# A change to a kernel

A Trainium2 kernel in Tile for eight cores. Each change is traced through the code before it is run; then its result is given, and at the end why.

## The inputs

From the reference program:

~~~python
D_MODEL = 1024
BATCH = 1
SEQ = 512
DEPTH = 2
RET_HEAD_DIM = 128
RET_WIDTH = D_MODEL // 2
RET_HEADS = RET_WIDTH // RET_HEAD_DIM
HGRN_HEAD_DIM = 128
HGRN_WIDTH = D_MODEL - RET_WIDTH
HGRN_HEADS = HGRN_WIDTH // HGRN_HEAD_DIM
MIX_WIDTH = RET_WIDTH + HGRN_WIDTH
IN_WIDTHS = [RET_WIDTH] * 4 + [HGRN_WIDTH] * 5
IN_COLS = sum(IN_WIDTHS)
RET_CHUNK = 128
HGRN_CHUNK = 64
ROPE_BASE = 10000.0
N_EXPERTS = 16
CAPACITY_FACTOR = 2
EXPERT_FF = 1024
NORM_EPS = 1e-6
kernel_name = "hymba_style_retention_hgrn2_expert_choice_encoder"
_drawn_inputs = setup_float32
def setup_float32(seed: int = 0) -> dict:
    key = jax.random.key(0)
    ks = jax.random.split(key, 14)
    f32 = jnp.float32
    x = jax.random.normal(ks[0], (BATCH, SEQ, D_MODEL), f32)
    norm1_g = 1.0 + 0.02 * jax.random.normal(ks[1], (DEPTH, D_MODEL), f32)
    w_in = jax.random.normal(ks[2], (DEPTH, D_MODEL, IN_COLS), f32) * D_MODEL ** -0.5
    ret_norm_g = 1.0 + 0.02 * jax.random.normal(ks[3], (DEPTH, RET_WIDTH), f32)
    hgrn_norm_g = 1.0 + 0.02 * jax.random.normal(ks[4], (DEPTH, HGRN_WIDTH), f32)
    w_out = jax.random.normal(ks[5], (DEPTH, MIX_WIDTH, D_MODEL), f32) * MIX_WIDTH ** -0.5
    lower_bounds = 0.1 * jax.random.normal(ks[6], (DEPTH, HGRN_WIDTH), f32)
    norm2_g = 1.0 + 0.02 * jax.random.normal(ks[7], (DEPTH, D_MODEL), f32)
    w_router = jax.random.normal(ks[8], (DEPTH, D_MODEL, N_EXPERTS), f32) * D_MODEL ** -0.5
    w_gate = jax.random.normal(ks[9], (DEPTH, N_EXPERTS, D_MODEL, EXPERT_FF), f32) * D_MODEL ** -0.5
    w_up = jax.random.normal(ks[10], (DEPTH, N_EXPERTS, D_MODEL, EXPERT_FF), f32) * D_MODEL ** -0.5
    w_down = jax.random.normal(ks[11], (DEPTH, N_EXPERTS, EXPERT_FF, D_MODEL), f32) * EXPERT_FF ** -0.5
    final_norm_g = 1.0 + 0.02 * jax.random.normal(ks[12], (D_MODEL,), f32)
    return {"x": x, "norm1_g": norm1_g, "w_in": w_in, "ret_norm_g": ret_norm_g,
            "hgrn_norm_g": hgrn_norm_g, "w_out": w_out, "lower_bounds": lower_bounds,
            "norm2_g": norm2_g, "w_router": w_router, "w_gate": w_gate, "w_up": w_up,
            "w_down": w_down, "final_norm_g": final_norm_g}
def setup_float32(seed=0):
    import zlib
    import numpy as np
    out = dict(_drawn_inputs(seed))
    spreads = {}
    factors = {'ret_norm_g': 8.966,
     'hgrn_norm_g': 8.664,
     'lower_bounds': 7.022,
     'final_norm_g': 8.324,
     'norm2_g': 4.857}
    for name, (base, spread) in spreads.items():
        noise = np.random.default_rng([zlib.crc32(name.encode()), seed]).standard_normal(out[name].shape)
        drawn = base * np.exp(spread * noise) if base else spread * noise
        out[name] = __import__('jax').numpy.asarray(drawn.astype(out[name].dtype))
    for name, factor in factors.items():
        out[name] = (out[name] * factor).astype(out[name].dtype)
    return out
def setup_inputs():
    return {k: jnp.asarray(v).astype(jnp.bfloat16) for k, v in setup_float32(0).items()}
~~~

## The kernel

This version passes the check below. Parts that the changes do not touch are left out, as marked.

~~~python
import math
import numpy as np
import ml_dtypes
from contextlib import ExitStack
from concourse import mybir
import concourse.bass as bass
BF = mybir.dt.bfloat16
F16 = mybir.dt.float16
F32 = mybir.dt.float32
AF = mybir.ActivationFunctionType
OP = mybir.AluOpType
AX = mybir.AxisListType
SYNC = mybir.DependencyInfo(mybir.DependencyClass.Sync, mybir.DependencyReason.DATA)
G8 = [list(range(8))]
ALL = ("core_a", "core_b", "hbm")
TINY = 2.0 ** -126
def input_shard_spec():
    return {
        "w_gate": (None, ALL, None, None),
        "w_up": (None, ALL, None, None),
        "w_down": (None, ALL, None, None),
    }
def core_tables():
# ... lines 24 to 26 left out
    for c in range(8):
        p, h = c // 2, c % 2
        lg = math.log1p(-(2.0 ** (-5.0 - p)))
        D = np.exp(lg * np.abs(a[:, None] - a[None, :])) * 128.0 ** -0.5
        D = D.reshape(2, 128, 256).transpose(1, 0, 2).reshape(128, 512)
# ... lines 32 to 47 left out
    return np.stack(f).astype(np.float32), np.stack(b).astype(ml_dtypes.bfloat16)
def shared_tables():
    a = np.arange(128)
    s, t = a[:, None], a[None, :]
    u = np.arange(32)[None, :]
    b16 = (s % 32) // 16 == u // 16
    masks = [b16 & (s % 32 <= u), b16 & (s % 32 >= u)]
    pair = (s % 64) == (t % 64)
    cols = np.stack([a % 64, np.full(128, 1 / 128.0), np.full(128, 1e-6)], 1)
    f = np.concatenate([pair, cols] + masks, 1).astype(np.float32)
    b = np.concatenate([s == t, np.ones((128, 64)), (s < t) * TINY], 1).astype(ml_dtypes.bfloat16)
    return f, b
def kernel(tc, ins, outs):
    nc = tc.nc
    V, A, P, T, S = nc.vector, nc.scalar, nc.gpsimd, nc.tensor, nc.sync
    pid = nc.partition_id()
    head = pid // 2
# ... lines 65 to 71 left out
    def gate(dma, after):
        if after is not None:
            tc.add_manual_dep(dma.ins, after.ins.name, SYNC, reason="dma slot")
        return dma
    with tc.sbuf_pool(name="sb", bufs=1) as sb, tc.psum_pool(name="ps", bufs=8) as pp, ExitStack() as stack:
        mp = stack.enter_context(tc.sbuf_pool(name="mix0", bufs=1))
        def ps(name="ps"):
            return pp.tile([128, 512], F32, name=name, tag="ps")
        def load_tables_set(after=None):
            if after is None:
                A.preload_act_table_set("natural_log_exp_and_others")
            else:
                with tc.issue_after(after.ins):
                    A.preload_act_table_set("natural_log_exp_and_others")
        load_tables_set()
        warmB = sb.tile([128, 512], BF, name="warmB")
        warm0 = V.memset(warmB[:], 1.0)
        def warm(n, after):
            q = ps("warm")
            for j in range(n):
                gate(T.matmul(q[:], warmB[:, 0:128], warmB[:], start=True, stop=True), after if j == 0 else None)
        xin = mp.tile([128, 2, 1024], BF, name="xin", tag="big")
        cb = sb.tile([128, 320], BF, name="cb")
        g8 = sb.tile([8, 128], BF, name="g8")
        A.dma_start(out=cb[:], in_=cb_d[:, :])
        for t in range(2):
            S.dma_start(out=xin[:, t, :], in_=ins["x"][0, bass.ds(256 * hf + 128 * t, 128), :])
        A.dma_start(out=g8[:], in_=ins["norm1_g"][0].rearrange("(k p) -> k p", p=128))
        idB, onesB, NL = cb[:, 0:128], cb[:, 128:192], cb[:, 192:320]
        WIN_ORDER = (5, 6, 4, 1, 2, 7, 0, 8, 3)
        def load_win(l, after=None, mid=None, w=None, part=(0, 9)):
            if w is None:
                w = sb.tile([128, 8, 9, 128], BF, name="win", tag="W")
            src = ins["w_in"][l].rearrange("(k p) c -> p k c", p=128)
            for j in range(*part):
                g = WIN_ORDER[j]
                o = head * 128 + g * 512
                if j == 4 and mid is not None:
                    mid()
                gate(S.dma_start(out=w[:, :, j, :], in_=src[:, :, bass.ds(o, 128)]), after)
            return w
        def load_wout(l, y, after=None):
            w = sb.tile([128, 4, 1024], BF, name="wout", tag="W") if (l, y) == (1, 0) else mp.tile([128, 4, 1024], BF, name="wout", tag=f"wout{y}")
            gate(S.dma_start(out=w[:], in_=ins["w_out"][l, 512 * y:512 * y + 512, :].rearrange("(k p) c -> p k c", p=128)), after)
            return w
        KEYS = [(u, e, f) for f in range(2) for u in range(2) for e in range(2)] + [(2, e, f) for f in range(2) for e in range(2)]
        NMS = ("w_gate", "w_up", "w_down")
        wexp = [{}, {}]
        def load_half(l, n, pool, bufs, after, part=(0, 8)):
            u, e, f = KEYS[n]
            if part[0] == 0:
                wexp[l][KEYS[n]] = pool.tile([128, 8, 512], BF, name="wexp", tag="wexp", bufs=bufs)
            ks = slice(*part)
            gate(S.dma_start(out=wexp[l][KEYS[n]][:, ks, :],
                             in_=ins[NMS[u]][l, e].rearrange("(k p) c -> p k c", p=128)[:, ks, f * 512:(f + 1) * 512]), after)
        ccf = sb.tile([128, 1286], F32, name="ccf")
        win = load_win(0, mid=lambda: S.dma_start(out=ccf[:], in_=ccf_d[bass.ds(pid, 1), :, :].rearrange("o p f -> p (o f)")))
        cs = sb.tile([128, 195], F32, name="cs")
        S.dma_start(out=cs[:], in_=cs_d[:, :])
        ccb = sb.tile([48, 386], BF, name="ccb")
        S.dma_start(out=ccb[:], in_=ccb_d[bass.ds(pid, 1), 0:48, :].rearrange("o p f -> p (o f)"))
        cosT, sinT = ccf[:, 0:256], ccf[:, 256:512]
        h1c, h0c, sgn = (ccf[:, 512 + j:513 + j] for j in range(3))
# ... lines 135 to 137 left out
        pairM = cs[:, 0:128]
        iota64, inv128, epsc = cs[:, 128:129], cs[:, 129:130], cs[:, 130:131]
        mA = cs[:, 131:195].rearrange("p (d t) -> p d t", d=2)
        selB = [ccb[:, e * 128:(e + 1) * 128] for e in range(2)]
        selS, sel2 = ccb[:, 256:384], ccb[:, 384:386]
        for n in range(3):
            load_half(0, n, sb, 9, None)
        xb = sb.tile([128, 512], BF, name="xb", tag="xb")
        for c in range(2):
            for z in range(2):
                S.dma_start(out=xb[c * 64 + z * 32:c * 64 + z * 32 + 32, :], in_=ins["x"][0, bass.ds(256 * z + 32 * pid, 32), c * 512:(c + 1) * 512])
        colb = sb.tile([128, 6], BF, name="colb")
        for l in range(2):
            for j, nm in enumerate(("ret_norm_g", "hgrn_norm_g")):
                S.dma_start(out=colb[:, 2 * l + j:2 * l + j + 1], in_=ins[nm][l, bass.ds(head * 128, 128)].rearrange("(p o) -> p o", o=1))
        wrt = sb.tile([128, 2, 8, 16], BF, name="wrt")
        wr = [wrt[:, l] for l in range(2)]
        g2t = sb.tile([128, 2, 512], BF, name="g2t")
        g2 = [g2t[:, l] for l in range(2)]
        g1t = sb.tile([128, 512], BF, name="g1t")
        gft = sb.tile([128, 512], BF, name="gft")
        def load_router():
            S.dma_start(out=wrt[:], in_=ins["w_router"].rearrange("l (k p) c -> p l k c", p=128))
            for c in range(2):
                S.dma_start(out=g2t[c * 64:(c + 1) * 64], in_=ins["norm2_g"][:, c * 512:(c + 1) * 512].partition_broadcast(64))
        def load_late(after):
            for t, src in ((g1t, ins["norm1_g"][1]), (gft, ins["final_norm_g"])):
                for c in range(2):
                    gate(S.dma_start(out=t[c * 64:(c + 1) * 64, :], in_=src[c * 512:(c + 1) * 512].partition_broadcast(64)), after)
            for l in range(2):
                gate(S.dma_start(out=colb[:, 4 + l:5 + l], in_=ins["lower_bounds"][l, bass.ds(head * 128, 128)].rearrange("(p o) -> p o", o=1)), after)
        onesF = sb.tile([128, 256], F32, name="onesF")
        P.memset(onesF[:], 1.0)
        h = sb.tile([128, 512], F32, name="h")
        junk = sb.tile([128, 512], F32, name="junk")
        colf = sb.tile([128, 6], F32, name="colf")
        idF = sb.tile([128, 128], F32, name="idF")
        idH = sb.tile([128, 128], F16, name="idH")
        lb1 = sb.tile([128, 2], F32, name="lb1")
        def rstd_of(acc_ap, n, nparts=128):
            r = sb.tile([128, 1], F32, name="rstd", tag="rstd", bufs=3)
            A.activation(r[:], acc_ap, AF.Ln, scale=1.0 / n, bias=epsc)
            A.activation(r[:], r[:], AF.Exp, scale=-0.5)
            return r
        def norm_scale():
            ss = sb.tile([128, 2], F32, name="ss", tag="ss", bufs=2)
            q = ps()
            for w in range(2):
                A.activation(junk[:, w * 256:(w + 1) * 256], h[:, w * 256:(w + 1) * 256], AF.Square, accum_out=ss[:, w:w + 1])
                T.matmul(q[:, 0:1], pairM, ss[:, w:w + 1], start=(w == 0), stop=(w == 1))
            return rstd_of(q[:, 0:1], 1024)
        HALVES = (slice(0, 256), slice(256, 512))
        def gained(gb, pool, E):
            t = pool.tile([128, 512], F32, name="hg", tag="xf")
            for sl in HALVES:
                E.tensor_tensor(t[:, sl], h[:, sl], gb[:, sl], OP.mult)
            return t
        def transposed(hl, make, dst, after=None):
            for a in range(2):
                for w, sl in enumerate(HALVES):
                    q = pp.tile([128, 2, 128], BF, name="psT", tag="ps")
# ... lines 199 to 207 left out
                if after is not None:
                    after(a)
        def exchange(*parts):
            with tc.collective(replica_groups=G8, shared_outs=[p[0] for p in parts], sems=len(parts)) as c:
                incs = [c.remote_dma_broadcast_einops(dst, src, remote_sem=sem, **kw) for sem, (dst, src, kw) in zip(c.sems, parts)]
                for sem, inc, p in zip(c.sems, incs, parts):
                    c.wait_inc(sem, inc, acquire=[p[0]])
        GATHER = dict(repeat="R p f -> S p R f")
        TO_ALL = dict(rearrange="R p S f -> S p R f")
        for l in range(2):
            if l == 1:
                mp = stack.enter_context(tc.sbuf_pool(name="mix1", bufs=1))
            QK = mp.tile([128, 2, 2, 256], F32, name="QK")
            P.memset(QK[:], 0.0)
            xa = mp.tile([128, 2, 8, 256], BF, name="xa", tag="xa")
            if l == 0:
                r4 = sb.tile([128, 2], F32, name="r4")
                gcol = sb.tile([128, 8], F32, name="gcol")
                epsc0 = sb.tile([128, 1], F32, name="epsc0")
                rowR = mp.tile([128, 256], F32, name="rowR")
                dg = mp.tile([128, 2, 128], F32, name="dg", tag="gz")
                V.memset(epsc0[:], 1e-6)
                warm(8, warm0)
                gp8 = pp.tile([128, 8], BF, name="gp8", tag="ps")
                T.transpose(gp8[:], g8[:], idB[0:8, 0:8])
                V.tensor_copy(gcol[:], gp8[:])
                for t in range(2):
                    q = pp.tile([128, 8, 128], BF, name="psT", tag="ps")
                    for k in range(8):
                        T.transpose(q[:, k, :], xin[:, t, k * 128:(k + 1) * 128], idB)
                    sqj = mp.tile([128, 1024], BF, name="sqj", tag="xA")
                    A.activation(sqj[:], xin[:, t, :], AF.Square, accum_out=r4[:, t:t + 1])
                    xg32 = mp.tile([128, 8, 128], F32, name="xg32", tag=("exs", "post")[t])
# ... lines 241 to 251 left out
            else:
                allT = mp.tile([128, 2, 8, 8, 32], BF, name="allT", tag="allT")
                hl = mp.tile([128, 2, 512], BF, name="hl", tag="xL", bufs=2)
                xT = mp.tile([128, 2, 4, 2, 8, 32], BF, name="xT", tag="big")
                hg = gained(g1t, mp, V)
                r1 = norm_scale()
                xf = mp.tile([128, 512], F32, name="xf", tag="em")
                def make(a, sl):
                    if a == 0:
                        if sl.start == 0:
                            V.tensor_scalar(hl[:, 0, sl], hg[:, sl], r1[:], None, OP.mult)
                        else:
                            A.activation(hl[:, 0, sl], hg[:, sl], AF.Copy, scale=r1[:])
                            V.tensor_scalar(xf[:], hg[:], r1[:], None, OP.mult)
                    else:
                        V.tensor_tensor(hl[:, 1, sl], xf[:, sl], hl[:, 0, sl], OP.subtract)
                def copies(a):
                    x1 = xT[:, a, 0].rearrange("p z k i -> p (z k i)")
                    A.activation(xT[:, a, 1].rearrange("p z k i -> p (z k i)"), x1, AF.Copy)
                    V.tensor_copy(xT[:, a, 2:4].rearrange("p q z k i -> p q (z k i)"), x1.unsqueeze(1).to_broadcast([128, 2, 512]))
                transposed(hl, make, lambda a, j: xT[:, a, 0, :, j:8:4, :].rearrange("p z c i -> p c z i"), copies)
                exchange(*[(allT[:, a].rearrange("p r k i -> p r (k i)"), xT[:, a].rearrange("p q z k i -> p (q z) (k i)"), TO_ALL)
                           for a in range(2)])
                for a in range(2):
                    for s in range(2):
                        src = allT[:, a, 4 * s:4 * s + 4, :, :].rearrange("p r k i -> p k r i")
                        dst = xa[:, a, :, s * 128:(s + 1) * 128].rearrange("p k (r i) -> p k r i", r=4)
                        if a == 0:
                            got = P.tensor_copy(dst, src)
                        else:
                            A.activation(dst, src, AF.Copy)
                for n in range(6):
                    load_half(1, n, sb, 9, got)
                warm(6, added)
                with tc.issue_after(got.ins):
                    P.tensor_copy(colf[:, 4:6], colb[:, 4:6])
                lbm = sb.tile([128, 1], F32, name="lbm")
                lbf = colf[:, 4:6]
                V.tensor_tensor(lbm[:], lbf[:, 0:1], lbf[:, 1:2], OP.max)
                V.tensor_scalar(lbf, lbf, lbm[:], None, OP.subtract)
                A.activation(lbf, lbf, AF.Exp)
                V.tensor_tensor(lbm[:], lbf[:, 0:1], lbf[:, 1:2], OP.add)
# ... lines 294 to 296 left out
            if l == 0:
                V.tensor_copy(idH[:], idB)
            def proj(ps_ap, g, t0, t1):
                n = 0
                for a in range(2):
                    for k in range(8):
                        rhs = xa[:, a, k, :] if l == 0 else allT[:, a, :, k, :]
                        T.matmul(ps_ap, win[:, k, g, :], rhs, start=(n == 0), stop=(n == 15))
                        n += 1
# ... lines 306 to 308 left out
            if l == 0:
# ... lines 310 to 313 left out
                rope_tab = mp.tile([128, 2, 256], F32, name="ropet", tag="xL0")
# ... lines 315 to 319 left out
            def normed(ps_ap, n, nm, tag):
                if l == 1:
                    return ps_ap
                t = mp.tile([128, 256 * n], F32, name=nm, tag=tag)
                V.tensor_tensor(t[:].rearrange("p (n t) -> p n t", n=n), ps_ap.rearrange("p (n t) -> p n t", n=n),
                                rowR[:].unsqueeze(1).to_broadcast([128, n, 256]), OP.mult)
                return t[:]
# ... lines 327 to 329 left out
            zz = mp.tile([128, 3, 768], F32, name="zz", tag="big")
# ... lines 331 to 333 left out
            q2 = mp.tile([128, 256], F32, name="q2", tag="q2")
            def sigmoid_chain(src, sl):
                V.tensor_scalar(z[:, sl], src, -40.0, None, OP.max)
                A.activation(ez[:, sl], z[:, sl], AF.Exp, scale=-1.0)
                A.activation(sg[:, sl], ez[:, sl], AF.Ln, bias=1.0)
# ... lines 339 to 349 left out
            pf = mp.tile([128, 2, 257], F32, name="pf", tag="pf")
# ... lines 351 to 356 left out
            xE = mp.tile([128, 2, 256], F32, name="xE", tag="xE")
            kE = mp.tile([128, 256], F32, name="kE", tag="kE")
            b2 = mp.tile([128, 2], F32, name="b2", tag="b2")
# ... lines 360 to 363 left out
            def rope(dst, src):
                t2 = mp.tile([128, 256], F32, name="t2", tag="t2")
                V.tensor_tensor(t2[0:64, :], src[64:128, :], sinr[64:128, :], OP.mult)
                V.tensor_tensor(t2[64:128, :], src[0:64, :], sinr[0:64, :], OP.mult)
                V.tensor_tensor(dst, src, cosr, OP.mult)
                V.tensor_tensor(dst, dst, t2[:], OP.add)
            kT = mp.tile([128, 256], F32, name="kT", tag="kT")
# ... lines 371 to 376 left out
            for s in range(2):
# ... lines 378 to 384 left out
                v = mp.tile([128, 256], F32, name=f"v{s}", tag=f"v{s}")
# ... lines 386 to 390 left out
            exs = mp.tile([128, 11, 256], F32, name="exs", tag="exs")
# ... lines 392 to 403 left out
            gz = mp.tile([128, 512], F32, name="gz", tag="gz")
            ge = mp.tile([128, 512], F32, name="ge", tag="ge")
            def silu_gate(y):
                sl = slice(256 * y, 256 * y + 256)
                V.tensor_scalar(gz[:, sl], normed(gp[:, sl], 1, "gn", "zq"), -80.0, None, OP.max)
                A.activation(ge[:, sl], gz[:, sl], AF.Exp, scale=-1.0)
                A.activation(ge[:, sl], ge[:, sl], AF.Ln, bias=1.0)
                A.activation(ge[:, sl], ge[:, sl], AF.Exp, scale=-1.0)
                gate(P.tensor_tensor(gz[:, sl], gz[:, sl], ge[:, sl], OP.mult), got_so if y == 1 else None)
            proj(gp[:, 0:256], 7, 0, 256)
            stp = ps("stp")
            for y in range(2):
                for s in range(2):
                    T.matmul(stp[:, y * 128:(y + 1) * 128], kx[:, y * 256 + s * 128:y * 256 + (s + 1) * 128],
                             vt[s][:, y * 128:(y + 1) * 128], start=(s == 0), stop=(s == 1))
            stated = A.activation(sst, stp[:, 0:256], AF.Copy)
            if l == 0:
                load_half(0, 3, sb, 9, stated, (0, 4))
            exchange((sall, sst, GATHER))
            so = mp.tile([128, 256], F32, name="so", tag="t2")
            qT = mp.tile([128, 256], F32, name="qT", tag="qT")
            rope(qT[:], qg[:, 0:256])
            qW = mp.tile([128, 256], F32, name="qW", tag="qW")
            P.tensor_tensor(qW[:], qT[:], wrow, OP.mult)
            xA = mp.tile([128, 2, 256], F32, name="xA", tag="xA")
            x2f = xA[:].rearrange("p d t -> p (d t)")
            V.tensor_tensor(xA[:].rearrange("p d (b u) -> p d b u", u=16),
                            tv.rearrange("p d (b u) -> p d b u", u=16),
                            pf[:, 0:2, 8:257:16].unsqueeze(3).to_broadcast([128, 2, 16, 16]), OP.subtract)
            V.tensor_scalar(x2f, x2f, -42.0, 42.0, OP.max, OP.min)
            ep = mp.tile([128, 2, 256], F32, name="ep", tag="ep")
            em = mp.tile([128, 2, 256], F32, name="em", tag="em")
# ... lines 436 to 448 left out
            S_ = ps("S_")
            for li, L in enumerate((16, 32, 64, 128)):
# ... lines 451 to 453 left out
                x = mp.tile([128, 2, 256], F32, name="xL", tag="xL", bufs=2)
# ... lines 455 to 459 left out
                else:
                    nm = mp.tile([128, 2], F32, name="nm", tag="nm")
# ... lines 462 to 467 left out
                else:
                    qkL = mp.tile([128, 2, 2, 256], F32, name="qkL", tag="qkL", bufs=2)
# ... lines 470 to 478 left out
                if li == 0:
                    for b in range(2):
                        for d in range(2):
                            for g in range(4):
                                c0 = b * 128 + 32 * g
                                T.matmul(S_[32 * g:32 * g + 32, b * 256 + c0:b * 256 + c0 + 32], kt[:, d, c0:c0 + 32], qt[:, d, c0:c0 + 32],
                                         start=(d == 0), stop=(d == 1))
                else:
                    for s0 in range(0, 256, 2 * L):
                        for d in range(2):
                            k0, q0 = s0 + d * L, s0 + (1 - d) * L
                            b = k0 // 128
                            T.matmul(S_[k0 - 128 * b:k0 - 128 * b + L, b * 256 + q0:b * 256 + q0 + L], kt[:, d, k0:k0 + L], qt[:, d, q0:q0 + L],
                                     start=True, stop=True)
            P.tensor_tensor(xE[:, 0, :], xE[:, 0, :], q2[:], OP.mult)
            post = mp.tile([128, 2176], F32, name="post", tag="post")
            sh = post[:, 0:512].rearrange("p (s t) -> p s t", s=2)
            sr = post[:, 512:1024].rearrange("p (s t) -> p s t", s=2)
            m1 = post[:, 1024:1152].rearrange("p (b d t) -> p b d t", d=2, b=2)
            sq = post[:, 1152:1664]
            mx = post[:, 1664:2176].rearrange("p (y t) -> p y t", y=2)
            if l == 0:
                A.activation(colf[:, 0:4], colb[:, 0:4], AF.Copy)
            rp = ps("rp")
            for s in range(2):
                T.matmul(rp[:, s * 256:(s + 1) * 256], kT[:, s * 128:(s + 1) * 128], qT[:], start=True, stop=True)
            V.tensor_tensor(sr, rp[:].rearrange("p (s t) -> p s t", s=2), Dret, OP.mult)
            got_so = P.tensor_copy(so[:], sall[:, bass.ds(2 * head + 1 - hf, 1), :].rearrange("p o f -> p (o f)"))
            V.tensor_tensor(m1, bA[:, 0:128].rearrange("p (b d t) -> p b d t", d=2, b=2),
                            mA.unsqueeze(1).to_broadcast([128, 2, 2, 32]), OP.mult)
            V.tensor_tensor(m1[:, :, 0, :], m1[:, :, 0, :], m1[:, :, 1, :], OP.add)
            for s in range(2):
                A.activation(sh[:, s, :], S_[:, s * 256:(s + 1) * 256], AF.Copy)
            dgn = post[:, 0:768].rearrange("p (b x) -> p b x", b=2)
            for g in range(4):
                rows = slice(32 * g, 32 * g + 32)
                V.tensor_tensor(dgn[rows, :, 32 * g:32 * g + 32], dgn[rows, :, 32 * g:32 * g + 32], m1[rows, :, 0, :], OP.add)
            silu_gate(0)
            proj(gp[:, 256:512], 8, 0, 256)
            if l == 0:
                load_router()
            wout = [load_wout(l, y, stated) for y in (1, 0)][::-1]
            silu_gate(1)
            gain_r, gain_h = colf[:, 2 * l:2 * l + 1], colf[:, 2 * l + 1:2 * l + 2]
            ro = ps("ro")
            for s in range(2):
                T.matmul(ro[:, 0:256], vt[s][:, 0:128], sr[:, s, :], start=(s == 0), stop=False)
            T.matmul(ro[:, 0:256], so[:, 0:128], qW[:], start=False, stop=True)
            ho = ps("ho")
            for s in range(2):
                T.matmul(ho[:, 0:256], vt[s][:, 128:256], sh[:, s, :], start=(s == 0), stop=False)
            A.activation(sq[:, 0:256], ro[:, 0:256], AF.Square)
            msq = ps("msq")
            T.matmul(msq[:, 0:256], onesF[:, 0:128], sq[:, 0:256], start=True, stop=True)
            T.matmul(ho[:, 0:256], so[:, 128:256], xE[:, 0, :], start=False, stop=True)
            rr = mp.tile([128, 256], F32, name="rr", tag="em")
            A.activation(rr[:], msq[:, 0:256], AF.Ln, scale=1.0 / 128, bias=epsc)
            A.activation(rr[:], rr[:], AF.Exp, scale=-0.5)
            V.scalar_tensor_tensor(mx[:, 0, :], ro[:, 0:256], gain_r, gz[:, 256:512], OP.mult, OP.mult)
            A.activation(sq[:, 256:512], ho[:, 0:256], AF.Square)
            msh = ps("msh")
            T.matmul(msh[:, 0:256], onesF[:, 0:128], sq[:, 256:512], start=True, stop=True)
            V.tensor_tensor(mx[:, 0, :], mx[:, 0, :], rr[:], OP.mult)
            V.scalar_tensor_tensor(mx[:, 1, :], ho[:, 0:256], gain_h, gz[:, 0:256], OP.mult, OP.mult)
            exb = mp.tile([128, 2304], F32, name="exb", tag="big")
            ab32, rb32 = exb[:, 0:768].rearrange("p (r f) -> p r f", r=8), exb[:, 768:1536].rearrange("p (r f) -> p r f", r=8)
            ab, rb = ab32.bitcast(BF), rb32.bitcast(BF)
            mr = exb[:, 1536:2048].bitcast(BF).rearrange("p (q m z i) -> p q m z i", q=4, m=4, z=2)
            mrs = exb[:, 2048:2304].rearrange("p (r i) -> p r i", r=8)
            A.activation(ab32[:, :, 64:96], msh[:, 0:256].rearrange("p (r i) -> p r i", r=8), AF.Copy)
            for y in (0, 1):
                mq = mx[:, y, :].rearrange("p (r i) -> p r i", r=8)
                hi = ab[:, :, 64 * y:64 * y + 32]
                A.activation(hi, mq, AF.Copy)
                if y == 0:
                    warm(16, None)
                packed = V.tensor_tensor(ab[:, :, 64 * y + 32:64 * y + 64], mq, hi, OP.subtract)
            exchange((rb32, ab32, TO_ALL))
            rv = rb[:, :, 0:128].rearrange("p (q z) (m i) -> p z q m i", z=2, m=4)
            mixed = V.tensor_copy(mr[:, :, :, 0, :], rv[:, 0])
            A.activation(mr[:, :, :, 1, :], rv[:, 1], AF.Copy)
            P.tensor_copy(mrs, rb32[:, :, 64:96])
            op = [ps("op0"), ps("op1")]
            for y in (1, 0):
                n = 0
                for q4 in range(4):
                    for a in range(2):
                        for c in range(2):
                            T.matmul(op[y][c * 64:(c + 1) * 64, :], mr[:, q4, 2 * y + a, :, :].rearrange("p z i -> p (z i)"),
                                     wout[y][:, q4, c * 512:(c + 1) * 512], start=(n == 0), stop=(n == 7))
                        n += 1
                if y == 1:
                    sp = ps("sp")
                    for c in range(2):
                        for q4 in range(4):
                            T.matmul(sp[c * 64:(c + 1) * 64, 0:1], mrs[:, 2 * q4:2 * q4 + 2, :].rearrange("p z i -> p (z i)"), inv128,
                                     start=(q4 == 0), stop=(q4 == 3))
                    rh = rstd_of(sp[:, 0:1], 512)
                    V.scalar_tensor_tensor(h[:], op[1][:], rh[:], (xb if l == 0 else h)[:], OP.mult, OP.add)
            V.tensor_tensor(h[:], h[:], op[0][:], OP.add)
            if l == 0:
                load_half(0, 3, sb, 9, mixed, (4, 8))
            for n in range(4, 7) if l == 0 else range(6, 9):
                load_half(l, n, sb, 9, mixed)
            stack.pop_all().close()
            with tc.sbuf_pool(name=f"moe{l}", bufs=1) as mo:
                hl2 = mo.tile([128, 2, 512], BF, name="hl2", tag="hl")
                xT2 = mo.tile([128, 2, 8, 64], BF, name="xT2", tag="xT")
                x16 = mo.tile([128, 512], F16, name="x16", tag="x16")
                xh = gained(g2[l], mo, P)
                def make2(a, sl):
                    if a == 0:
                        V.tensor_tensor(hl2[:, 0, sl], h[:, sl], g2[l][:, sl], OP.mult)
                    else:
                        V.tensor_tensor(hl2[:, 1, sl], xh[:, sl], hl2[:, 0, sl], OP.subtract)
                transposed(hl2, make2, lambda a, j: xT2[:, a, j:8:4, :].rearrange("p c (z i) -> p c z i", z=2))
                r2 = norm_scale()
                V.tensor_scalar(x16[:], xh[:], r2[:], None, OP.mult)
                xg = mo.tile([128, 8, 512], F16, name="xg", tag="xg")
# ... lines 598 to 603 left out
                af = mo.tile([64, 16], F32, name="af", tag="af")
                a3 = mo.tile([64, 3, 16], BF, name="a3", tag="a3")
                am = mo.tile([64, 2], F32, name="am", tag="am")
                top = V.reduce_max(am[:, 0:1], lg[0:64, 0:16], AX.X, negate=True)
                warm(5, top)
                V.tensor_scalar(am[:, 0:1], am[:, 0:1], r2[0:64, :], None, OP.mult)
                A.activation(af[:], lg[0:64, 0:16], AF.Exp, bias=am[:, 0:1], scale=r2[0:64, :], accum_out=am[:, 1:2])
                V.reciprocal(am[:, 1:2], am[:, 1:2])
                V.tensor_scalar(a3[:, 0, :], af[:], am[:, 1:2], None, OP.mult)
                V.scalar_tensor_tensor(af[:], af[:], am[:, 1:2], a3[:, 0, :], OP.mult, OP.subtract)
                V.tensor_copy(a3[:, 1, :], af[:])
                V.tensor_tensor(a3[:, 2, :], af[:], a3[:, 1, :], OP.subtract)
                afp = pp.tile([48, 64], BF, name="afp", tag="ps")
                T.transpose(afp[:], a3[:].rearrange("p a e -> p (a e)"), idB[0:64, 0:64])
                warm(3, None)
                aTm = mo.tile([48, 64], BF, name="aTm", tag="aTm")
                V.tensor_copy(aTm[:], afp[:])
                aT = mo.tile([48, 8, 64], BF, name="aT", tag="aT")
                exchange((aT[:], aTm[:], GATHER), (xg[:], x16[:], GATHER))
                aN = mo.tile([48, 512], BF, name="aN", tag="aN")
                seen = V.tensor_copy(aN[:].rearrange("p (z r i) -> p z r i", z=2, r=8), aT[:].rearrange("p r (z i) -> p z r i", z=2))
                if l == 0:
                    for n in range(7, 9):
                        load_half(l, n, sb, 9, seen)
                for n in range(9, 12):
                    load_half(l, n, mo, 3, seen)
                if l == 0:
                    load_late(seen)
                    win = load_win(1, seen, part=(0, 7))
                aR = aN[:]
                cp = ps("cp")
                for j in range(4):
                    T.matmul(cp[:, 2 * j:2 * j + 2], aN[:, 128 * j:128 * j + 128], sel2, start=True, stop=True)
                ac = mo.tile([128, 8], F32, name="ac", tag="ac")
                V.tensor_copy(ac[:], cp[:, 0:8])
                arp, arS = [], []
                for e in range(2):
                    ar = ps("ar")
                    T.matmul(ar[:], selB[e], aR, start=True, stop=True)
                    a_s = mo.tile([128, 512], F32, name="arS", tag="arS", bufs=2)
                    A.activation(a_s[:], ar[:], AF.Copy)
                    arp.append(ar)
                    arS.append(a_s)
                aes = ps("aes")
                T.matmul(aes[:], selS, aR, start=True, stop=True)
                rk = ps("rk")
                for j in range(4):
                    cms = []
                    for e in range(2):
                        cm = mo.tile([128, 512], BF, name="cm", tag="cm", bufs=6)
# ... lines 654 to 656 left out
                        R = P if (e, j) in ((0, 3), (1, 3), (1, 0)) else V
# ... lines 658 to 666 left out
                PT = mo.tile([128, 512], BF, name="PT", tag="PT")
                warm(2, cmp_)
                V.tensor_scalar(PT[:], rk[:], iota64, None, OP.is_equal)
                pd = [pp.tile([128, 4, 128], BF, name="pd", tag="ps") for _ in range(2)]
                PTd = mo.tile([128, 8, 2, 64], BF, name="PTd", tag="hl")
# ... lines 672 to 677 left out
                Pm = mo.tile([128, 8, 128], BF, name="Pm", tag="xf")
                A.activation(Pm[:, 0:4, :], pd[0][:], AF.Copy)
                V.tensor_copy(Pm[:, 4:8, :], pd[1][:])
                gt = mo.tile([128, 1], F32, name="gt", tag="gt")
                xe = mo.tile([128, 8, 128], F16, name="xe", tag="xe")
# ... lines 683 to 691 left out
                hid = mo.tile([128, 1024], F16, name="hid", tag="hid")
                hT = mo.tile([128, 8, 128], F16, name="hT", tag="hT")
                def gate_up(f, between=None):
                    gu = [ps("gpx"), ps("upx")]
                    for u in range(2):
                        if u == 1 and between is not None:
                            between()
                        for k in range(8):
                            for e in range(2):
                                T.matmul(gu[u][e * 64:(e + 1) * 64, :], xe[:, k, e * 64:(e + 1) * 64],
                                         wexp[l][u, e, f][:, k, :], start=(k == 0), stop=(k == 7))
                    s_ = A.activation(junk[:], gu[0][:], AF.Silu)
                    V.tensor_tensor(hid[:, f * 512:(f + 1) * 512], junk[:], gu[1][:], OP.mult)
                    return s_
                def turn(f):
                    hp = pp.tile([128, 4, 128], F16, name="hp", tag="ps")
                    for k in range(4):
                        T.transpose(hp[:, k, :], hid[:, (4 * f + k) * 128:(4 * f + k + 1) * 128], idH[:])
                    V.tensor_copy(hT[:, 4 * f:4 * f + 4, :], hp[:])
                yp = [ps("yp0"), ps("yp1")]
                def down(f, k0):
                    for k in range(k0, k0 + 4):
                        for e in range(2):
                            T.matmul(yp[f][e * 64:(e + 1) * 64, :], hT[:, k, e * 64:(e + 1) * 64],
                                     wexp[l][2, e, f][:, k, :], start=(k == 0), stop=(k == 7))
                gate_up(0)
                silu = gate_up(1, lambda: turn(0))
                down(0, 0)
                turn(1)
                down(1, 0)
                down(0, 4)
                down(1, 4)
                load_tables_set(silu)
                ydt = F16
                na = 1
                yh = mo.tile([128, na, 1024], F16, name="yh", tag="yh")
                ys = [mo.tile([128, 8, 256], ydt, name="ys", tag=tg) for tg in ("xg", "ys")]
                yr = mo.tile([128, 2, 8, 256], ydt, name="yr", tag="yr")
                for f in range(2):
                    sl = slice(f * 512, (f + 1) * 512)
                    if f == 0:
                        V.tensor_scalar(yh[:, 0, sl], yp[f][:], gt[:], None, OP.mult)
                    else:
                        A.activation(yh[:, 0, sl], yp[f][:], AF.Copy, scale=gt[:])
                for w in range(2):
                    for r2 in range(4):
                        yq = ps("yq")
                        for u in range(2):
                            r = 2 * r2 + u
                            for c in range(2):
                                T.matmul(yq[c * 64:(c + 1) * 64, u * 256:(u + 1) * 256], PTd[:, r, 0, :],
                                         yh[:, 0, c * 512 + w * 256:c * 512 + (w + 1) * 256], start=True, stop=True)
                        dst = ys[w][:, 2 * r2:2 * r2 + 2, :].rearrange("p r f -> p (r f)")
                        if r2 % 2 == 0:
                            A.activation(dst, yq[:], AF.Copy)
                        else:
                            V.tensor_copy(dst, yq[:])
                warm(8, None)
                exchange(*[(yr[:, w], ys[w][:], TO_ALL) for w in range(2)])
                for w in range(2):
                    hw = h[:, w * 256:(w + 1) * 256]
                    yt = ps("yt")
                    for r in range(8):
                        T.matmul(yt[:, 0:256], idH[:], yr[:, w, r, :], start=(r == 0), stop=(r == 7))
                    added = V.tensor_tensor(hw, hw, yt[:, 0:256], OP.add)
                    if l == 0 and w == 0:
                        load_win(1, added, w=win, part=(7, 9))
        hg = gained(gft, sb, V)
        rf = norm_scale()
        fo = sb.tile([128, 2, 256], BF, name="fo", tag="xb")
        fa = sb.tile([128, 2, 8, 256], BF, name="fa", tag="W")
        for w, sl in enumerate(HALVES):
            V.tensor_scalar(fo[:, w, :], hg[:, sl], rf[:], None, OP.mult)
        exchange(*[(fa[:, w], fo[:, w], GATHER) for w in range(2)])
        ov = outs[0][0].rearrange("(z r i) (c w f) -> w c z i r f", z=2, r=8, c=2, w=2)
        for w in range(2):
            for c in range(2):
                for z in range(2):
                    (S if z == 0 else A).dma_start(out=ov[w, c, z], in_=fa[c * 64 + z * 32:c * 64 + z * 32 + 32, w])
~~~

## The check

Each version is built for the chip and then run in the instruction-level simulator with its race detector on. The run must end, and the outputs must be finite and agree with the reference within bounds. A version can fail by a data race, a semaphore race, a deadlock, NaN or inf, wrong values, a read of memory that it has not written, or a refusal by the build. The simulator fills memory that was never written with NaN and refuses most reads of bytes that still belong to an earlier tile. Tile gives a tile its slot at its first write; tiles of one tag take their slots in the order in which the code first writes them, while other ready work may be reordered; a deadlock over slots is found when the kernel is built.

## Change 1, to the kernel above

~~~diff
--- before.py
+++ after.py
@@ -143,23 +143,24 @@
         for n in range(3):
             load_half(0, n, sb, 9, None)
         xb = sb.tile([128, 512], BF, name="xb", tag="xb")
-        for c in range(2):
-            for z in range(2):
-                S.dma_start(out=xb[c * 64 + z * 32:c * 64 + z * 32 + 32, :], in_=ins["x"][0, bass.ds(256 * z + 32 * pid, 32), c * 512:(c + 1) * 512])
         colb = sb.tile([128, 6], BF, name="colb")
-        for l in range(2):
-            for j, nm in enumerate(("ret_norm_g", "hgrn_norm_g")):
-                S.dma_start(out=colb[:, 2 * l + j:2 * l + j + 1], in_=ins[nm][l, bass.ds(head * 128, 128)].rearrange("(p o) -> p o", o=1))
+        def load_small(after):
+            for l in range(2):
+                for j, nm in enumerate(("ret_norm_g", "hgrn_norm_g")):
+                    gate(S.dma_start(out=colb[:, 2 * l + j:2 * l + j + 1], in_=ins[nm][l, bass.ds(head * 128, 128)].rearrange("(p o) -> p o", o=1)), after)
+            for c in range(2):
+                for z in range(2):
+                    gate(S.dma_start(out=xb[c * 64 + z * 32:c * 64 + z * 32 + 32, :], in_=ins["x"][0, bass.ds(256 * z + 32 * pid, 32), c * 512:(c + 1) * 512]), after)
         wrt = sb.tile([128, 2, 8, 16], BF, name="wrt")
         wr = [wrt[:, l] for l in range(2)]
         g2t = sb.tile([128, 2, 512], BF, name="g2t")
         g2 = [g2t[:, l] for l in range(2)]
         g1t = sb.tile([128, 512], BF, name="g1t")
         gft = sb.tile([128, 512], BF, name="gft")
-        def load_router():
-            S.dma_start(out=wrt[:], in_=ins["w_router"].rearrange("l (k p) c -> p l k c", p=128))
+        def load_router(after):
             for c in range(2):
-                S.dma_start(out=g2t[c * 64:(c + 1) * 64], in_=ins["norm2_g"][:, c * 512:(c + 1) * 512].partition_broadcast(64))
+                gate(S.dma_start(out=g2t[c * 64:(c + 1) * 64], in_=ins["norm2_g"][:, c * 512:(c + 1) * 512].partition_broadcast(64)), after)
+            gate(S.dma_start(out=wrt[:], in_=ins["w_router"].rearrange("l (k p) c -> p l k c", p=128)), after)
         def load_late(after):
             for t, src in ((g1t, ins["norm1_g"][1]), (gft, ins["final_norm_g"])):
                 for c in range(2):
@@ -280,7 +281,9 @@
                             got = P.tensor_copy(dst, src)
                         else:
                             A.activation(dst, src, AF.Copy)
-                for n in range(6):
+                load_win(1, got, w=win, part=(7, 9))
+                wout1 = load_wout(1, 1, got)
+                for n in range(3):
                     load_half(1, n, sb, 9, got)
                 warm(6, added)
                 with tc.issue_after(got.ins):
@@ -417,8 +420,6 @@
                     T.matmul(stp[:, y * 128:(y + 1) * 128], kx[:, y * 256 + s * 128:y * 256 + (s + 1) * 128],
                              vt[s][:, y * 128:(y + 1) * 128], start=(s == 0), stop=(s == 1))
             stated = A.activation(sst, stp[:, 0:256], AF.Copy)
-            if l == 0:
-                load_half(0, 3, sb, 9, stated, (0, 4))
             exchange((sall, sst, GATHER))
             so = mp.tile([128, 256], F32, name="so", tag="t2")
             qT = mp.tile([128, 256], F32, name="qT", tag="qT")
@@ -491,14 +492,10 @@
                             T.matmul(S_[k0 - 128 * b:k0 - 128 * b + L, b * 256 + q0:b * 256 + q0 + L], kt[:, d, k0:k0 + L], qt[:, d, q0:q0 + L],
                                      start=True, stop=True)
             P.tensor_tensor(xE[:, 0, :], xE[:, 0, :], q2[:], OP.mult)
-            post = mp.tile([128, 2176], F32, name="post", tag="post")
+            post = mp.tile([128, 1152], F32, name="post", tag="post")
             sh = post[:, 0:512].rearrange("p (s t) -> p s t", s=2)
             sr = post[:, 512:1024].rearrange("p (s t) -> p s t", s=2)
             m1 = post[:, 1024:1152].rearrange("p (b d t) -> p b d t", d=2, b=2)
-            sq = post[:, 1152:1664]
-            mx = post[:, 1664:2176].rearrange("p (y t) -> p y t", y=2)
-            if l == 0:
-                A.activation(colf[:, 0:4], colb[:, 0:4], AF.Copy)
             rp = ps("rp")
             for s in range(2):
                 T.matmul(rp[:, s * 256:(s + 1) * 256], kT[:, s * 128:(s + 1) * 128], qT[:], start=True, stop=True)
@@ -516,9 +513,14 @@
             silu_gate(0)
             proj(gp[:, 256:512], 8, 0, 256)
             if l == 0:
-                load_router()
-            wout = [load_wout(l, y, stated) for y in (1, 0)][::-1]
+                load_small(stated)
+                wout = [load_wout(0, y, stated) for y in (1, 0)][::-1]
+            else:
+                load_half(1, 3, sb, 9, stated)
+                wout = [load_wout(1, 0, stated), wout1]
             silu_gate(1)
+            if l == 0:
+                P.tensor_copy(colf[:, 0:4], colb[:, 0:4])
             gain_r, gain_h = colf[:, 2 * l:2 * l + 1], colf[:, 2 * l + 1:2 * l + 2]
             ro = ps("ro")
             for s in range(2):
@@ -527,42 +529,39 @@
             ho = ps("ho")
             for s in range(2):
                 T.matmul(ho[:, 0:256], vt[s][:, 128:256], sh[:, s, :], start=(s == 0), stop=False)
-            A.activation(sq[:, 0:256], ro[:, 0:256], AF.Square)
+            exb = mp.tile([128, 3072], F32, name="exb", tag="big")
+            ab, rb = exb[:, 0:1024].rearrange("p (r f) -> p r f", r=8), exb[:, 1024:2048].rearrange("p (r f) -> p r f", r=8)
+            mr = exb[:, 2048:2560].bitcast(BF).rearrange("p (q m z i) -> p q m z i", q=4, m=4, z=2)
+            mrs = exb[:, 2560:2816].rearrange("p (r i) -> p r i", r=8)
+            mt = exb[:, 2816:3072].rearrange("p (r i) -> p r i", r=8)
+            def owned(ap):
+                return ap.rearrange("p (r i) -> p r i", r=8)
+            T.matmul(ho[:, 0:256], so[:, 128:256], xE[:, 0, :], start=False, stop=True)
+            warm(14, None)
+            A.activation(ab[:, :, 64:96], owned(ro[:, 0:256]), AF.Square)
+            V.scalar_tensor_tensor(ab[:, :, 0:32], owned(ro[:, 0:256]), gain_r, owned(gz[:, 256:512]), OP.mult, OP.mult)
+            A.activation(ab[:, :, 96:128], owned(ho[:, 0:256]), AF.Square)
+            packed = V.scalar_tensor_tensor(ab[:, :, 32:64], owned(ho[:, 0:256]), gain_h, owned(gz[:, 0:256]), OP.mult, OP.mult)
+            exchange((rb, ab, TO_ALL))
+            def split(src, y):
+                mh = mr[:, :, 2 * y, :, :]
+                sv = src.rearrange("p (q z) i -> p q z i", z=2)
+                A.activation(mh, sv, AF.Copy)
+                return V.tensor_tensor(mr[:, :, 2 * y + 1, :, :], sv, mh, OP.subtract)
             msq = ps("msq")
-            T.matmul(msq[:, 0:256], onesF[:, 0:128], sq[:, 0:256], start=True, stop=True)
-            T.matmul(ho[:, 0:256], so[:, 128:256], xE[:, 0, :], start=False, stop=True)
+            T.matmul(msq[:, 0:256], onesF[:, 0:128], rb[:, :, 64:96], start=True, stop=True)
+            P.tensor_copy(mrs, rb[:, :, 96:128])
+            mixed = split(rb[:, :, 32:64], 1)
             rr = mp.tile([128, 256], F32, name="rr", tag="em")
             A.activation(rr[:], msq[:, 0:256], AF.Ln, scale=1.0 / 128, bias=epsc)
             A.activation(rr[:], rr[:], AF.Exp, scale=-0.5)
-            V.scalar_tensor_tensor(mx[:, 0, :], ro[:, 0:256], gain_r, gz[:, 256:512], OP.mult, OP.mult)
-            A.activation(sq[:, 256:512], ho[:, 0:256], AF.Square)
-            msh = ps("msh")
-            T.matmul(msh[:, 0:256], onesF[:, 0:128], sq[:, 256:512], start=True, stop=True)
-            V.tensor_tensor(mx[:, 0, :], mx[:, 0, :], rr[:], OP.mult)
-            V.scalar_tensor_tensor(mx[:, 1, :], ho[:, 0:256], gain_h, gz[:, 0:256], OP.mult, OP.mult)
-            exb = mp.tile([128, 2304], F32, name="exb", tag="big")
-            ab32, rb32 = exb[:, 0:768].rearrange("p (r f) -> p r f", r=8), exb[:, 768:1536].rearrange("p (r f) -> p r f", r=8)
-            ab, rb = ab32.bitcast(BF), rb32.bitcast(BF)
-            mr = exb[:, 1536:2048].bitcast(BF).rearrange("p (q m z i) -> p q m z i", q=4, m=4, z=2)
-            mrs = exb[:, 2048:2304].rearrange("p (r i) -> p r i", r=8)
-            A.activation(ab32[:, :, 64:96], msh[:, 0:256].rearrange("p (r i) -> p r i", r=8), AF.Copy)
-            for y in (0, 1):
-                mq = mx[:, y, :].rearrange("p (r i) -> p r i", r=8)
-                hi = ab[:, :, 64 * y:64 * y + 32]
-                A.activation(hi, mq, AF.Copy)
-                if y == 0:
-                    warm(16, None)
-                packed = V.tensor_tensor(ab[:, :, 64 * y + 32:64 * y + 64], mq, hi, OP.subtract)
-            exchange((rb32, ab32, TO_ALL))
-            rv = rb[:, :, 0:128].rearrange("p (q z) (m i) -> p z q m i", z=2, m=4)
-            mixed = V.tensor_copy(mr[:, :, :, 0, :], rv[:, 0])
-            A.activation(mr[:, :, :, 1, :], rv[:, 1], AF.Copy)
-            P.tensor_copy(mrs, rb32[:, :, 64:96])
+            V.tensor_tensor(mt, rb[:, :, 0:32], owned(rr[:]), OP.mult)
+            split(mt, 0)
             op = [ps("op0"), ps("op1")]
             for y in (1, 0):
                 n = 0
-                for q4 in range(4):
-                    for a in range(2):
+                for a in range(2):
+                    for q4 in range(4):
                         for c in range(2):
                             T.matmul(op[y][c * 64:(c + 1) * 64, :], mr[:, q4, 2 * y + a, :, :].rearrange("p z i -> p (z i)"),
                                      wout[y][:, q4, c * 512:(c + 1) * 512], start=(n == 0), stop=(n == 7))
@@ -571,14 +570,14 @@
                     sp = ps("sp")
                     for c in range(2):
                         for q4 in range(4):
-                            T.matmul(sp[c * 64:(c + 1) * 64, 0:1], mrs[:, 2 * q4:2 * q4 + 2, :].rearrange("p z i -> p (z i)"), inv128,
+                            T.matmul(sp[c * 64:(c + 1) * 64, 0:1], mrs[:, 2 * q4:2 * q4 + 2, :].rearrange("p z i -> p (z i)"), onesF[:, 0:1],
                                      start=(q4 == 0), stop=(q4 == 3))
                     rh = rstd_of(sp[:, 0:1], 512)
                     V.scalar_tensor_tensor(h[:], op[1][:], rh[:], (xb if l == 0 else h)[:], OP.mult, OP.add)
             V.tensor_tensor(h[:], h[:], op[0][:], OP.add)
             if l == 0:
-                load_half(0, 3, sb, 9, mixed, (4, 8))
-            for n in range(4, 7) if l == 0 else range(6, 9):
+                load_router(mixed)
+            for n in range(3, 6) if l == 0 else range(4, 7):
                 load_half(l, n, sb, 9, mixed)
             stack.pop_all().close()
             with tc.sbuf_pool(name=f"moe{l}", bufs=1) as mo:
@@ -622,14 +621,13 @@
                 exchange((aT[:], aTm[:], GATHER), (xg[:], x16[:], GATHER))
                 aN = mo.tile([48, 512], BF, name="aN", tag="aN")
                 seen = V.tensor_copy(aN[:].rearrange("p (z r i) -> p z r i", z=2, r=8), aT[:].rearrange("p r (z i) -> p z r i", z=2))
-                if l == 0:
-                    for n in range(7, 9):
-                        load_half(l, n, sb, 9, seen)
+                for n in range(6 if l == 0 else 7, 9):
+                    load_half(l, n, sb, 9, seen)
                 for n in range(9, 12):
                     load_half(l, n, mo, 3, seen)
                 if l == 0:
                     load_late(seen)
-                    win = load_win(1, seen, part=(0, 7))
+                    win = load_win(1, seen, part=(0, 4))
                 aR = aN[:]
                 cp = ps("cp")
                 for j in range(4):
@@ -718,8 +716,8 @@
                 silu = gate_up(1, lambda: turn(0))
                 down(0, 0)
                 turn(1)
+                down(0, 4)
                 down(1, 0)
-                down(0, 4)
                 down(1, 4)
                 load_tables_set(silu)
                 ydt = F16
@@ -755,7 +753,7 @@
                         T.matmul(yt[:, 0:256], idH[:], yr[:, w, r, :], start=(r == 0), stop=(r == 7))
                     added = V.tensor_tensor(hw, hw, yt[:, 0:256], OP.add)
                     if l == 0 and w == 0:
-                        load_win(1, added, w=win, part=(7, 9))
+                        load_win(1, added, w=win, part=(4, 7))
         hg = gained(gft, sb, V)
         rf = norm_scale()
         fo = sb.tile([128, 2, 256], BF, name="fo", tag="xb")
~~~

### Trace

1. Hunks in order.
 - Hunk 1: `load_small(after)` wraps the `xb` and `colb[:, 0:4]` loads; `load_router(after)` gates `g2t` and `wrt`.
 - Hunk 2: in layer 1, `load_win(1, got, w=win, part=(7, 9))` and `wout1 = load_wout(1, 1, got)`; three `wexp` halves instead of six.
 - Hunk 3: the split load of half 3 at `stated` goes.
 - Hunk 4: `post` shrinks to 1152 columns; `sq`, `mx` and the ScalarE write of `colf[:, 0:4]` go.
 - Hunk 5: `load_small(stated)`, new `wout` lists, a GpSimd write of `colf[:, 0:4]`.
 - Hunk 6: `exb` becomes 3072 columns in tag `big`; the exchange carries raw F32 products and squares; the norm and bf16 split come after it; `msh` goes; loops over `a` and `q4` swap.
 - Hunk 7: `sp` uses `onesF[:, 0:1]`; `load_router(mixed)`; new half ranges.
 - Hunks 8 to 10: half ranges at `seen`, `win` parts (0, 4) and (4, 7), order of `down`.

2. Are `xb` and `colb[:, 0:4]` written before any read? `load_small(stated)` stands before `P.tensor_copy(colf[:, 0:4], colb[:, 0:4])`. Its loop gives `colb` columns 0, 1 (l=0) and 2, 3 (l=1). `xb` rows are 0:32, 32:64, 64:96 and 96:128, all 512 columns. The first `xb` read is the `V.scalar_tensor_tensor(h[:], op[1][:], ...)` further down. Columns 4:6 remain with `load_late`. `gain_r` and `gain_h` are consumed after the GpSimd copy, and layer 1 uses columns 2:4 of the same copy. GpSimd converts bf16 to F32 in SBUF here, with no PSUM operand.

3. Does any reader of `wrt` or `g2t` precede `load_router(mixed)`? The printed reads of `g2[l]` are `gained(g2[l], mo, P)` and `make2`, both below. The router matmuls are in omitted lines; the printed use that leads there, `lg`, is below too. `mixed` is the VectorE subtraction returned by `split(rb[:, :, 32:64], 1)`, defined before it is passed.

4. Is every slice of the layer-1 `win` filled? Part (0, 4) allocates tile `W` and fills j = 0 to 3. Part (4, 7) at `added`, w == 0, fills 4, 5, 6. Part (7, 9) at `got` fills 7, 8 ahead of the definition of `proj` in layer 1. `j == 4` with `mid` None calls nothing. All nine are present before `proj(gp[:, 0:256], 7, ...)` and `proj(gp[:, 256:512], 8, ...)`.

5. Can tag `W` lock up? `load_wout(1, 0, stated)` takes `W` after `proj` of 8 in code order, and that projection needs neither it nor a later SyncE DMA. `fa` takes the slot after the output matmuls. `wout1` has its own tag in mix1. The list `[load_wout(1, 0, stated), wout1]` puts y = 0 at index 0; layer 0's reversed list does likewise. No cycle forms.

6. Do the expert halves fit nine slots? Layer 0: 0–2 at start, 3–5 at `mixed`, 6–8 at `seen`, 9–11 in `mo` with three buffers. Layer 1: 0–2 at `got`, 3 at `stated`, 4–6 at `mixed`, 7–8 at `seen`, 9–11 in `mo`. Each n occurs once with `part=(0, 8)`, so each tile is created and fully written. Layer 1's tiles need layer-0 slots whose last readers are the layer-0 `gate_up` and `down`, all ahead. No gate names an instruction that follows its DMA's consumers.

7. Space: `big` was 9216 bytes (`zz`, old `exb`), now 3072·4 = 12288, up 3072. `post` was 8704, now 4608; `xg32` in that tag needs 4096. Down 4096, so the mix pools shrink by 1024 net.

8. Do the remaining `post` views fit? `m1` ends at 1152. `dgn` covers 768 columns: b=1, g=3 starts at 384 + 96 = 480, which is `sh` s=1 column 224, the intended diagonal block.

9. Is `exb` written over live `zz`? The first write is the Square into `ab[:, :, 64:96]`. Tile makes it wait for the release of the previous `big` tile. Between the new and old first writes, the printed lines read only `ro`, `ho`, `gz`, `so`, `xE` and norm tiles, so no `zz` reader is stranded behind it.

10. Is `ab` complete before it is sent? Columns 64:96 and 96:128 come from ScalarE, 0:32 and 32:64 from VectorE: all 128 per r. `ab` is 0:1024, `rb` 1024:2048, `mr` 2048:2560 (1024 bf16 = 4·4·2·32), `mrs` 2560:2816, `mt` 2816:3072. Nothing overlaps. Both ends are F32 `[128, 8, 128]`.

11. Operand legality: each scalar_tensor_tensor takes one PSUM input and one SBUF input. The Trainium skill's PSUM page allows VectorE only one tensor input from PSUM, and that is met. `split` has free dims 4, 2, 32, three of them, with SBUF operands at partition 0. `rb` flows to GpSimd from SBUF only.

12. Do ScalarE and VectorE collide on `ro` or `ho`? The PSUM page states that even two reads on one bank and quadrant raise an error. Both are Tile tiles, and Tile serializes two engines in one bank of a tensor. `ho` is closed by the `so` matmul before either read in code.

13. Does the retention norm survive the move? The sender sends group r of its 32 tokens to core r, so `rb[:, S, :]` holds head q, half z, features on partitions. `msq` over `rb[:, :, 64:96]` sums 128 features for each (S, i): 256 columns, the same per-head sum as before. `rr` uses 1/128, and `owned(rr[:])` matches the (S, i) order. The product with gain and gate was already linear in the norm, so `mt` equals the old `mx[:, 0]`.

14. Is the scale of `sp` right? Earlier `mrs` held the sum replicated on 128 partitions, so 1/128 undid the replication. Now `mrs` holds individual squares, and `onesF[:, 0:1]` sums them over partitions, with four q4 over heads. The divisor 512 in `rstd_of` agrees.

15. Split indices: y=1 writes m = 2, 3; y=0 writes m = 0, 1. Matmuls read `2 * y + a`. With `a` outer, n runs 0 to 7 for each y, with start only at (a=0, q4=0) and stop at (1, 3). The two c values use partitions 0:64 and 64:128, different quadrants, so their starts do not clear each other.

16. PSUM slots: after `ro` and `ho` come `warm`, `msq`, op1, `sp`, op0. `warm` has no reader, and `ro` and `ho` are freed by the packing. Fewer tiles are live than with `msq` and `msh` both before packing.

17. `down` order: (0,0), `turn(1)`, (0,4), (1,0), (1,4). `hT[:, 4:8]` is written by `turn(1)` before k = 4. Each `yp[f]` runs k 0 to 7 in order in its own bank.

18. Partly omitted: `core_tables` and the body of `transposed`; neither decides any place above. `inv128`, `mx`, `sq` and `msh` have no remaining printed reader.

19. Weighing: no fault emerged. The riskiest new access is the read of raw `rb` squares for `msq` right after the exchange; `c.wait_inc(sem, inc, acquire=[p[0]])` on `rb` closes it, and the algebra in steps 13 and 14 closes its values. The forecast is a pass, with residual risk in omitted readers.

Verdict before the run: it passes the check (chance of passing: 86 in 100).

### Result

The version passed the check.

## Why change 1 passed

A near version read memory that it had not written, or went out of bounds:

~~~text
concourse.bass_interp.WorkerFailure: Worker process crashed during simulation: 1 (exit code 1), 2 (exit code 1), 3 (exit code 1), 4 (exit code 1), 5 (exit code 1), 6 (exit code 1), 7 (exit code 1), 8 (exit code 1)
Worker 1 raised RuntimeError: Attempt to read data for sbuf tensor colb_143 (id: 18) accessed memory that's uninitialized
(The other workers' errors are in this exception's `raised`, and on stderr.)
~~~

From that version to this one:

~~~diff
--- before.py
+++ after.py
@@ -497,6 +497,4 @@
             sr = post[:, 512:1024].rearrange("p (s t) -> p s t", s=2)
             m1 = post[:, 1024:1152].rearrange("p (b d t) -> p b d t", d=2, b=2)
-            if l == 0:
-                A.activation(colf[:, 0:4], colb[:, 0:4], AF.Copy)
             rp = ps("rp")
             for s in range(2):
@@ -522,4 +520,6 @@
                 wout = [load_wout(1, 0, stated), wout1]
             silu_gate(1)
+            if l == 0:
+                P.tensor_copy(colf[:, 0:4], colb[:, 0:4])
             gain_r, gain_h = colf[:, 2 * l:2 * l + 1], colf[:, 2 * l + 1:2 * l + 2]
             ro = ps("ro")
~~~

The easiest place to break was the four gain columns, `colb[:, 0:4]`. Before the change, `colb[:, 0:4]` was loaded in the setup code, well ahead of `A.activation(colf[:, 0:4], colb[:, 0:4], AF.Copy)`. The change moves those loads into `load_small`, called as `load_small(stated)` after `proj(gp[:, 256:512], 8, 0, 256)`.

The near version left the copy where `post` is set up, before that call in code order. Tile tracks dependencies in the order in which the code issues accesses, so the copy had no earlier writer to wait for, and the later load only became a write after a read. The message names `colb_143` as uninitialized. It does not name the instruction, but the two versions differ in this copy alone, and the version that places it after the loads passes, so the copy is the read at fault.

The passing version has `P.tensor_copy(colf[:, 0:4], colb[:, 0:4])` after `silu_gate(1)`, so all four column loads precede it and Tile adds the wait. `gain_r` and `gain_h` are read only afterwards, in the two packing instructions. The deciding rule comes from the code order and the message: in unrolled code like this, Tile's tracking gives a read no dependency on a write issued later in code order. In the kernel before the change, the early load protected the same copy.

On a chip. No chip run of this version is shown, and a pass in the simulator leaves that open.

The trace in hindsight. Step 2 decided it: it lists the four `colb` columns and sets `load_small(stated)` ahead of the copy, which is exactly what the near version lacked.

One step is false in its wording. Step 9 says the lines between "read only" `ro`, `ho`, `gz`, `so`, `xE` and norm tiles; they also read `gain_r`, `gain_h`, `onesF` and, in the old code, `mx`. None of these is `zz`, so its conclusion stands.

The other numbers recount: 12288 − 9216 = 3072, 8704 − 4608 = 4096, 384 + 96 = 480. Step 3 leans on left-out lines for the router matmuls, and step 9 sees only printed `zz` readers. The run settles both doubts for the simulator.

To carry over. When a load is moved into a function that is called later, check that every reader of the columns it loads, including small copies and casts, stands after the call in code order.
